# A change to a kernel

A Trainium2 kernel in raw Bass. Each change is traced through the code before it is run; then its result is given, and at the end why.

## The inputs

From the reference program:

~~~python
D_MODEL = 1024
BATCH = 1
SEQ = 512
DEPTH = 1
FOURIER_GROUPS = 4
FOURIER_WIDTH = D_MODEL // 2
FOURIER_GROUP_DIM = FOURIER_WIDTH // FOURIER_GROUPS
MLA_HEADS = 8
QK_NOPE_DIM = 64
QK_ROPE_DIM = 32
V_HEAD_DIM = (D_MODEL // 2) // MLA_HEADS
Q_LORA_RANK = 384
KV_LORA_RANK = 256
Q_BLOCK = 128
ROPE_THETA = 10000.0
D_FF = 2816
NORM_EPS = 1e-6
N_ADA = 9
W_IN_COLS = FOURIER_WIDTH + Q_LORA_RANK + KV_LORA_RANK + QK_ROPE_DIM + 2 * D_MODEL
SPLIT_1 = FOURIER_WIDTH
SPLIT_2 = SPLIT_1 + Q_LORA_RANK
SPLIT_3 = SPLIT_2 + KV_LORA_RANK
SPLIT_4 = SPLIT_3 + QK_ROPE_DIM
HEAD_DIM = 64
NSA_HEADS = 8
NSA_KV = 2
DSA_HEADS = 8
IDX_HEADS = 4
IDX_DIM = 64
CMP_LEN = 32
CMP_STRIDE = 16
CMP_HIDDEN = 2 * HEAD_DIM
SLC_LEN = 64
SLC_TOPN = 16
WIN = 512
DSA_TOPK = 256
D_FF_2 = 4 * D_MODEL
D_MIX = (NSA_HEADS + DSA_HEADS) * HEAD_DIM
EPS = 1e-6
SLC_Q_BLOCK = 16
NEG = -1e30
NSA_COLS = [NSA_HEADS * HEAD_DIM] + [NSA_KV * HEAD_DIM] * 6 + [NSA_HEADS * 3]
D_IN = sum(IN_COLS)
def setup_inputs(seed=0):
    out = dict(first_inputs(seed))
    for name, value in second_inputs(seed + 1).items():
        if name != "x":
            out[name + "_2"] = value
    return out
def setup_inputs(seed=0):
    import zlib
    import numpy as np
    out = dict(_drawn_inputs(seed))
    spreads = {}
    factors = {'ada_b': 4.127,
     'ffn1_norm': 8.0,
     'mix_norm': 8.0,
     'q_norm': 8.0,
     'w_q_up': 8.0,
     'kv_norm': 8.0,
     'w_kv_up': 4.817,
     'w_mla_out': 4.517,
     'ffn2_norm': 8.0,
     'b_ada_2': 3.469,
     'g_pre_mix_2': 4.467,
     'g_post_mix_2': 8.0,
     'g_pre_ffn_2': 8.0,
     'g_post_ffn_2': 8.0,
     'cmp_pe_k_2': 8.0,
     'cmp_pe_v_2': 56.514,
     'cmp_w1_k_2': 3.105,
     'cmp_w2_k_2': 3.165}
    for name, (base, spread) in spreads.items():
        noise = np.random.default_rng([zlib.crc32(name.encode()), seed]).standard_normal(out[name].shape)
        drawn = base * np.exp(spread * noise) if base else spread * noise
        out[name] = __import__('jax').numpy.asarray(drawn.astype(out[name].dtype))
    for name, factor in factors.items():
        out[name] = (out[name] * factor).astype(out[name].dtype)
    return out
~~~

## The kernel

This version passes the check below. Parts that the changes do not touch are left out, as marked.

~~~python
from contextlib import ExitStack
import numpy as np
import concourse.bass as bass
from concourse import mybir
F32 = mybir.dt.float32
F32R = mybir.dt.float32r
I32 = mybir.dt.int32
ALU = mybir.AluOpType
ACT = mybir.ActivationFunctionType
AX = mybir.AxisListType.X
P = 128
D = 1024
T = 512
NC = D // P
NQ = T // P
# ... lines 16 to 20 left out
NSA_HEADS, NSA_KV, HD = 8, 2, 64
# ... lines 22 to 32 left out
PT_SLOT = 3 * PT_ROW + 512
# ... lines 34 to 61 left out
ADA_1 = 9 * D // 256
ADA_STEPS = ADA_1 + 6 * D // 256
# ... lines 64 to 69 left out
V_FFN1, V_MIX, V_FFN2, V_FINAL, V_QN, V_KVN, V_ADA1 = 0, 8, 16, 24, 32, 35, 37
V_ADA2, V_PREMIX, V_POSTMIX, V_PREFFN, V_POSTFFN = 128, 176, 184, 192, 200
V_PE = 256
A_FFN1, A_MIX, A_FFN2, A_PREMIX, A_POSTMIX, A_PREFFN, A_POSTFFN, A_G1, A_G3 = range(0, 72, 8)
X_INIT, X_F1A, X_F1B, X_MIX, X_F2A, X_F2B, X_FINAL, X_ATT, X_END = range(0, 72, 8)
def constants():
# ... lines 76 to 86 left out
    for qc in range(NQ):
# ... lines 88 to 101 left out
def build(nc, a, out):
# ... lines 103 to 111 left out
    def sem(name):
        return ctx.enter_context(nc.semaphore(name))
# ... lines 114 to 116 left out
    xT = place("xT", [P, NC, T])
    h_hi = place("h_hi", [P, NC, T], F32R)
    h_lo = place("h_lo", [P, NC, T], F32R)
    tt = place("tt", [P, 2, T])
    sq = place("sq", [P, 2, T])
    rb = place("rb", [P, T])
    sq_sum = place("sq_sum", [P, T])
    std = place("std", [P, T])
    ones = place("ones", [P, P])
    kst = place("kst", [P, K_COLS])
    vec = place("vec", [P, 320])
    mod = place("mod", [P, 120])
    fac = place("fac", [P, 72])
    cT = place("cT", [P, 2, NC])
    eps, free, tiny = vec[:, 110:112], vec[:, 112:120], vec[:, 120:121]
    gain2 = vec[:, 208:216]
# ... lines 133 to 138 left out
    x_nat = place("x_nat", [P, NQ, D], at=at(0))
# ... lines 140 to 152 left out
    sq_sum2 = place("sq_sum2", [P, T], at=at(88))
    u_hi = place("u_hi", [P, 4, T], F32R, at=at(46))
    u_lo = place("u_lo", [P, 4, T], F32R, at=at(54))
    a_hi = place("a_hi", [P, NQ, 4, 256], F32R, at=at(62))
# ... lines 157 to 160 left out
    v_all = place("v_all", [P, NQ, T], at=at(78))
    tab1 = place("tab1", [P, 2, T], at=at(36))
    rp_raw1 = place("rp_raw1", [P, 2, T], at=at(40))
    o_nat1 = place("o_nat1", [P, NQ, MLA_HEADS * V_DIM], at=at(16))
# ... lines 165 to 173 left out
    v2 = place("v2", [P, NQ, 320], at=at(26))
# ... lines 175 to 186 left out
    gsig = place("gsig", [P, NQ, 24], at=at(14))
    wsc = place("wsc", [P, NQ, 4], at=at(14.5))
# ... lines 189 to 204 left out
    y2 = place("y2", [P, NC, T], at=at(64))
    small1 = place("small1", [P, 64], at=at(90))
    sg3 = place("sg3", [P, 4, T], at=at(80))
    o_nat = place("o_nat", [P, NQ, D], at=at(0))
    pos1 = place("pos1", [P, T], I32, at=at(44))
    pos2 = place("pos2", [P, T], I32, at=at(86))
    ps = ctx.enter_context(nc.psum_tensor("ps", [P, 8, 512], F32))
    B_ADA, B_NORM, B_NORM2 = 4, 5, 6
# ... lines 213 to 215 left out
    raw_in = [sem("raw_in0"), sem("raw_in1")]
    hi_done = sem("hi_done")
    split_done = sem("split_done")
    tile_used = sem("tile_used")
    x_in = [sem(f"x_in{j}") for j in range(4)]
    kst_in, vec_in, pos_in, w2_in = sem("kst_in"), sem("vec_in"), sem("pos_in"), sem("w2_in")
    set_up = sem("set_up")
    x_tr, vec_tr, vec_ready, c_ready = sem("x_tr"), sem("vec_tr"), sem("vec_ready"), sem("c_ready")
    ada_in = [sem("ada_in0"), sem("ada_in1")]
    ada_summed, ada_mm, mod_read = sem("ada_summed"), sem("ada_mm"), sem("mod_read")
    dve_step = sem("dve_step")
    x_ready, y_ready = sem("x_ready"), sem("y_ready")
# ... lines 228 to 233 stand in the diff
    f3 = {s: sem(f"ffn3_{s}") for s in ("relu", "sq", "hid")}
    win_mm, win_hi, win_free = sem("win_mm"), sem("win_hi"), sem("win_free")
    ang, sin_done = sem("ang"), sem("sin_done")
    rp_mm, rp_raw, rp_rot, rp_out = sem("rp_mm"), sem("rp_raw"), sem("rp_rot"), sem("rp_out")
    kv_mm, kv_ev, kr_copied = sem("kv_mm"), sem("kv_ev"), sem("kr_copied")
    at_s, at_nm, at_exp, at_tr, at_ev, at_pv, at_o, at_pt = (sem(f"at_{s}") for s in ("s", "nm", "exp", "tr", "ev", "pv", "o", "pt"))
    pr_inv, pr_p, pr_pv, pr_o = (sem(f"pair_{s}") for s in ("inv", "p", "pv", "o"))
    o_hi_done, o_lo_done = sem("o_hi_done"), sem("o_lo_done")
    gate_mm, gate_done, yb_mm, yb_read, yb_sum, yb_hi, yb_lo = (
        sem(s) for s in ("gate_mm", "gate_done", "yb_mm", "yb_read", "yb_sum", "yb_hi", "yb_lo"))
    wo_mm = sem("wo_mm")
    nat_mm, nat_sig, nat_ev = sem("nat_mm"), sem("nat_sig"), sem("nat_ev")
    ix_mm, ix_relu, ix_acc = sem("ix_mm"), sem("ix_relu"), sem("ix_acc")
    vc_ev, blk_t, blk_hi_done, blk_lo_done = sem("vc_ev"), sem("blk_t"), sem("blk_hi_done"), sem("blk_lo_done")
    blk_same = sem("blk_same")
    cm_o, cm_o_ev = sem("cmp_o"), sem("cmp_o_ev")
    cm_hid, cm_hid_ev = sem("cm_hid"), sem("cm_hid_ev")
    cm_raw, cm_pe, cm_kv, cm_kv_ev = sem("cm_raw"), sem("cm_pe"), sem("cm_kv"), sem("cm_kv_ev")
    cm_s, cm_sub, cm_exp, cm_p, cm_tr, cm_ev = (sem(f"cmp_{s}") for s in ("s", "sub", "exp", "p", "tr", "ev"))
    out_tr, out_ev, out_done = sem("out_tr"), sem("out_ev"), sem("out_done")
    wo2_mm = sem("wo2_mm")
# ... lines 255 to 260 stand in the diff
    def last_added(i):
        return added(i, NC - 2 if i in DIRECT else ON_DVE - 1)
    block = ctx.enter_context(nc.Block())
    def start_ada(q):
        return ada_more[:, q - 2] if 2 <= q < 7 else ada[:, q % 2]
    def w2d(w):
        return w.rearrange("o (k p) m -> p (o k) m", p=P)
    def tile_plan():
        t = {}
        w_in, w_in2 = w2d(a["w_in"]), w2d(a["w_in_2"])
        def whole(src):
            return [(src, 0, src.shape[2], 0, 0)], src.shape[1], src.shape[2]
        for j, (c0, n) in enumerate(((IN_Q, 256), (IN_Q + 256, 256), (IN_KV + P, P + ROPE_1), (0, 256), (256, 256))):
# ... lines 274 to 289 left out
        def parts(*names):
            loads, c = [], 0
            for name, n in names:
                first = I2[name] if isinstance(name, str) else I2[name[0]] + name[1]
                loads.append((w_in2[:, :, first:first + n], c, n, 0, 0))
# ... lines 295 to 335 left out
    def signal(ins, s, i, per, tiles=1):
        ins.then_inc(tile_used, tiles) if i % per == per - 1 else ins.then_inc(s, 1)
# ... lines 338 to 352 left out
    def _(sp):
# ... lines 354 to 373 left out
        def load_gu(n0, i, w, it0, u, first=False):
            if not first:
# ... lines 376 to 382 left out
        for i in range(2):
            halves, gate_w, up_w, down_w = ffn_tiles(i)
            for half, (n0, it0, iters) in enumerate(halves):
                i0 = 0
                s0 = (ADA_START, ADA_START + 16, 38, 50)[2 * i + half]
                if n0 == 0:
                    sp.wait_ge(c_in, 32)
                    sp.wait_ge(vec_in, 16 * N_VEC)
                    for q, s in enumerate(START_STEPS):
# ... lines 392 to 395 left out
                        if q in (1, 5):
                            load_gu(0, 0, (gate_w, up_w)[q == 5], 0, int(q == 5), first=True)
# ... lines 398 to 442 left out
    def mla_units():
        return [dict(q=(lambda h, qc: q_all[:, h, P * qc:P * qc + P]), k=(lambda h, n: k_all[:, h, 0:n]), h=h,
                     width=lambda qc: T, mask=None, gate=None, scale=QK ** -0.5,
# ... lines 446 to 487 left out
    def turned(t):
        first = PT_SLOT * (2 * (t // 8 % 2) + t % 2)
        return lambda a, n: pt2[:, first + a:first + a + n]
# ... lines 491 to 493 left out
    pt = sq
# ... lines 495 to 503 left out
    def _(pool):
        def split(n, kc, cols, i=0, per=0, first=False, rows=P, between=lambda q: None):
# ... lines 506 to 510 left out
            elif n in (W_QD[0], W_CMP[1]):
                pool.wait_ge(tile_used, n - 2)
            elif n == W_OUT2:
                pool.wait_ge(tile_used, n)
            elif n in W_NAT:
                pool.wait_ge(tile_used, W_IN2)
            elif n in (W_IN2 + 4, W_IN2 + 5):
                pool.wait_ge(tile_used, n - 3)
            elif not first:
                pool.wait_ge(tile_used, i * per + (n - 1))
            pool.tensor_tensor(hi[:, 0:8], src[:, 0:8], ones[:, 0:8], ALU.mult)
# ... lines 522 to 536 left out
        for i in range(2):
            for n0, it0, iters in ffn_tiles(i)[0]:
                if n0 == 0:
                    pool.wait_ge(set_up, 1)
                    split(0, NC, 256, first=True)
                    split(1, NC, 256, first=True)
# ... lines 543 to 573 left out
    def _(pe):
# ... lines 575 to 582 left out
                    middle()
                last = mm3(o, wh[:, k, c0:c0 + m], wl[:, k, c0:c0 + m], xh[:, k0 + k], xl[:, k0 + k],
                           start and k == 0, stop and k == kc - 1)
            return last
        def pair_of_groups(banks, n, h_ready, first_done=None):
            wh, wl = slot(w_hi, n, NC, 256), slot(w_lo, n, NC, 256)
            for k in range(NC):
                pe.wait_ge(h_lo_done, h_ready + k + 1)
                for m in range(2):
                    c = slice(P * m, P * m + P)
                    last = mm3(ps[:, banks[m]], wh[:, k, c], wl[:, k, c], h_hi[:, k], h_lo[:, k], k == 0, k == NC - 1)
                    if first_done is not None and k == NC - 1 and m == 0:
                        last.then_inc(first_done, 1)
# ... lines 596 to 615 stand in the diff
                last = pe.matmul(ps[:, B_NORM2], ones[:], sq[:, m % 2], start=False, stop=m == NC - 1)
            last.then_inc(f_sum, 1)
        def ada_mm_step(s, i=0, per=0, col=None):
            pe.wait_ge(ada_summed, i * per + (s + 1 - ROWS))
            for half in range(2):
                c = 2 * s + half
                o = ps[:, B_ADA, c:c + 1] if per == 0 else ps[:, B_ADA, bass.ds(i * (2 * per) + c, 1)]
                last = pe.matmul(o, ada_sum[:, s % 2, P * half:P * half + P], ones[:, 0:1], start=True, stop=True)
            last.then_inc(ada_mm, 1)
        pe.wait_ge(id_in, 16)
        for m in range(NC):
            if m % 2 == 0:
                pe.wait_ge(x_in[m // 2], 16)
            if m >= 4:
                pe.wait_ge(x_ready, X_INIT + m - 3)
            for c in range(NQ):
                last = pe.transpose(ps[:, m % 4, P * c:P * c + P], x_nat[:, c, P * m:P * m + P], ident)
            last.then_inc(x_tr, 1)
        pe.wait_ge(vec_in, 16 * N_VEC)
        pe.transpose(ps[:, B_NORM2, 0:109], vnat[0:109, 0, :], ident[0:109, 0:109])
        pe.transpose(ps[:, B_NORM2, 128:208], vnat[0:80, 1, :], ident[0:80, 0:80])
        for j in range(2):
            last = pe.transpose(ps[:, B_NORM2, V_PE + 32 * j:V_PE + 32 * j + 32], pe_nat[:, j, :], ident[0:32, 0:32])
# ... lines 639 to 649 left out
        def start_columns(pair):
            if pair:
                pe.wait_ge(mod_read, pair)
            for q, ready in ((0, row_ready), (1, ada_summed)):
                pe.wait_ge(ready, pair + 1)
                rows = slice(0, (1, P)[q])
                for half in range(2):
                    c = 2 * START_STEPS[2 * pair + q] + half
                    last = pe.matmul(ps[:, B_ADA, c:c + 1], ada_sum[rows, q, P * half:P * half + P], ones[rows, 0:1],
# ... lines 659 to 692 left out
        def run_ffn(i):
            f = ffn[i]
            halves = ffn_tiles(i)[0]
            for half, (n0, it0, iters) in enumerate(halves):
# ... lines 697 to 699 left out
                first = i == 0 and half == 0
                if first:
                    gate_up(0, 0, 0, tiles=(1,))
                with pe.Fori(int(first), iters) as it:
# ... lines 704 to 739 left out
        for i, (b, s) in enumerate(((B_NORM, sq_sum), (B_NORM2, sq_sum2))):
            pe.wait_ge(l_acc, (3, 5)[i])
            pe.matmul(ps[:, b], ones[:], s[:], start=True, stop=True).then_inc(l_sum, 1)
# ... lines 743 to 755 left out
        for j in range(2):
            pe.wait_ge(split_done, W_DFT_S + j + 1)
            th, tl = slot(w_hi, W_DFT_S + j, 4, T), slot(w_lo, W_DFT_S + j, 4, T)
            for gr in range(4):
                if j == 0:
                    pe.wait_ge(win_free, 15 + gr)
                for c in range(NQ):
                    lo = (a_lo_0, a_lo_1)[c // 2][:, c % 2, gr, P * j:P * j + P]
                    last = mm3(ps[:, (g + gr) % 4], a_hi[:, c, gr, P * j:P * j + P], lo, th[:, c], tl[:, c],
                               j == 0 and c == 0, j == 1 and c == NQ - 1)
                if j == 1:
                    signal(last, win_mm, gr, 4)
                elif gr == 3:
                    last.then_inc(tile_used, 1)
        g += 4
        for j in range(2):
# ... lines 772 to 774 left out
            for first in (0, 2):
                pe.wait_ge(win_free, g - 2)
                for k in range(4):
                    if j == 0 and first == 0 and k >= 2:
                        pe.wait_ge(win_free, 19 + k)
                    for m in (first, first + 1):
                        c = slice(P * m, P * m + P)
                        last = mm3(ps[:, (g + m - first) % 4], wh[:, k, c], wl[:, k, c], u_hi[:, k], u_lo[:, k], k == 0, k == 3)
# ... lines 783 to 812 left out
        for c in range(NQ):
# ... lines 814 to 819 left out
            signal(last, kv_mm, i, MLA_HEADS + NQ)
        def attention(att):
# ... lines 822 to 830 left out
            def transposes(t):
# ... lines 832 to 835 left out
                for c in range(x["width"](qc) // P):
                    last = pe.transpose(ps[:, B_T[t % 2], P * c:P * c + P],
                                        att["p"][:, t % 3, P * c:P * c + P], ident)
# ... lines 839 to 850 left out
            def turn_pair(u):
# ... lines 852 to 858 left out
                for qc in range(NQ):
                    last = pe.transpose(ps[:, B_PAIR, P * qc:P * qc + P],
                                        att["o"][:, qc, x["col"] - HD:x["col"] + HD], ident)
# ... lines 862 to 872 left out
        pe.wait_ge(kv_ev, MLA_HEADS + NQ)
# ... lines 874 to 898 left out
                if k == NC - 1:
                    signal(last, wo_mm, i, 2)
        for i in range(2, 8):
            n = W_OUT + i // 2
            if i % 2 == 0:
                pe.wait_ge(split_done, n + 1)
            pe.wait_ge(yb_read, 5 + i) if i < 4 else pe.wait_ge(x_ready, X_MIX + i - 3)
            signal(group(ps[:, i % 4], n, NC, 256, P * (i % 2), P, h_hi, h_lo), wo_mm, i, 2)
        norm_sum(2)
        run_ffn(1)
        norm_sum(N_FINAL_PRE)
        final_sum()
        r = [0]
# ... lines 912 to 918 stand in the diff
            r[0] += 1
        def next_tile(n):
            pe.wait_ge(split_done, n + 1)
        n = W_IN2
        next_tile(n)
        pe.wait_ge(rp_raw, 9)
        signal(pair_of_groups((1, 0), n, 24, rp_mm), rp_mm, 1, 2)
        r[0] = 2
        n = W_IN2 + 1
        next_tile(n)
        for c in range(2):
            proj(n, c)
        def natural(c):
# ... lines 932 to 934 left out
            o = ps[:, 6 + c % 2, 0:NAT].rearrange("p (u m) -> p u m", u=2)
            for k in range(NC):
                th, tl = (t[:, :, NAT // 2 * k:NAT // 2 * k + NAT // 2] for t in (nat_hi, nat_lo))
                last = mm3(o, h_hi[:, k, s], h_lo[:, k, s], th, tl, k == 0, k == NC - 1)
            signal(last, nat_mm, c, NQ, tiles=2)
        def index_scores(i):
            if i == 0:
                pe.wait_ge(rp_out, 9 + 4)
            else:
                pe.wait_ge(ix_relu, 2 * i)
            qc = 1 + i // 2
            w = P * (qc + 1)
            for side in range(2):
                pe.matmul(ps[:, 4 + side, 0:w], half_of(qi, side, i % 2)[:, P * qc:P * qc + P], half_of(ki, side)[:, 0:w],
                          start=True, stop=True).then_inc(ix_mm, 1)
        next_tile(W_NAT[1])
        natural(0)
        natural(1)
        natural(2)
        index_scores(0)
        natural(3)
        index_scores(1)
        for j in range(2):
            next_tile(W_IN2 + 4 + j)
            for c in range(2):
                proj(W_IN2 + 4 + j, c)
                index_scores(2 + 2 * j + c)
        n = W_IN2 + 6
        next_tile(n)
        proj(n, 0)
        pe.wait_ge(nat_ev, NQ)
        group(ps[:, 6], n, NC, 256, P, P, h_hi, h_lo).then_inc(tile_used, 1)
# ... lines 967 to 978 left out
        def hidden_turn(j):
# ... lines 980 to 982 left out
            pe.transpose(ps[:, (4, 5)[j], 0:66], hid_nat[:, j], ident[0:66, 0:66]).then_inc(cm_hid, 1)
# ... lines 984 to 999 left out
        for qc in range(NQ):
# ... lines 1001 to 1017 left out
        def pair_transposes(s):
            for t in (2 * s, 2 * s + 1):
# ... lines 1020 to 1024 left out
                for c in range(s % 4 + 1):
                    last = pe.transpose(ps[:, B_T2[t % 2], P * c:P * c + P], p2[:, (t + 4) % P_SLOTS, P * c:P * c + P], ident)
# ... lines 1027 to 1047 left out
        def turn_compressed():
            pe.wait_ge(cm_sub, 2)
            for b in range(2):
                pe.wait_ge(cm_p, b + 1)
                for gr in range(2):
                    for q in range(2):
                        last = pe.transpose(ps[:, 4 + 2 * b, P * (2 * gr + q):P * (2 * gr + q) + P],
                                            cs[:, b, P * (2 * q + gr):P * (2 * q + gr) + P], ident)
# ... lines 1056 to 1102 left out
        norm_sum(6)
        for m in range(NC):
            pe.wait_ge(x_ready, X_END + m + 1)
            if m >= 4:
                pe.wait_ge(out_ev, m - 3)
            for c in range(NQ):
                last = pe.transpose(ps[:, m % 4, P * c:P * c + P], xT[:, m, P * c:P * c + P], ident)
            last.then_inc(out_tr, 1)
    def norm_squares(act, i, ready, first, src, chunks=range(NC)):
        for m in chunks:
            act.wait_ge(ready, first + m + 1)
            if m >= 2:
                act.wait_ge(n_acc, added(i, m - 2))
            elif i:
                act.wait_ge(n_acc, last_added(i - 1))
            act.activation(sq[:, m % 2], src[:, m], ACT.Square).then_inc(n_sq, 1)
    def norm_root(act, i):
# ... lines 1120 to 1126 stand in the diff
            act.wait_ge(h_t, 8 * i + m + 1)
            act.activation(h_hi[:, m], tt[:, m % 2], ACT.Identity, bias=mod[:, shift + m:shift + m + 1]).then_inc(h_hi_done, 1)
    @block.scalar
    def _(act):
        def rows(v, lo, n, r, c=0):
            src = v.rearrange("o (m p) -> (o m) p", p=P) if len(v.shape) == 2 else v.rearrange("(m p) -> m p", p=P)
            act.dma_start(vnat[r:r + n, c, :], src[lo:lo + n]).then_inc(vec_in, 16)
        for j, name in enumerate(("c", "c_2")):
            act.dma_start(cT[:, j, :], a[name].rearrange("o (p j) -> p (o j)", j=NC)).then_inc(c_in, 16)
        for name, n, r in (("ffn1_norm", 8, V_FFN1), ("mix_norm", 8, V_MIX), ("ffn2_norm", 8, V_FFN2),
                           ("final_norm", 8, V_FINAL), ("q_norm", 3, V_QN), ("kv_norm", 2, V_KVN), ("ada_b", 72, V_ADA1)):
            rows(a[name], 0, n, r)
        for name, n, r in (("b_ada_2", 48, V_ADA2), ("g_pre_mix_2", 8, V_PREMIX), ("g_post_mix_2", 8, V_POSTMIX),
# ... lines 1140 to 1147 left out
        norm_squares(act, 0, x_ready, X_INIT, xT)
        for pair in range(4):
# ... lines 1150 to 1155 left out
            mod_high(act, 0, 0, chunks=(2 * pair, 2 * pair + 1))
        def run_ffn(i):
# ... lines 1158 to 1164 left out
            if i == 0:
                norm_squares(act, 1, x_ready, X_F1B, xT)
            else:
                norm_squares(act, 3, x_ready, X_F2B, xT, chunks=range(4))
                sines(tab2, 1)
                norm_squares(act, 3, x_ready, X_F2B, xT, chunks=range(4, NC))
        run_ffn(0)
        norm_root(act, 1)
        mod_high(act, 1, 24)
        for j in range(5):
            act.wait_ge(win_free, j + 1)
            act.wait_ge(l_acc, j - 1) if j >= 2 else act.wait_ge(n_sum, 2)
            act.activation(sq[:, j % 2], lat[:, j], ACT.Square).then_inc(l_sq, 1)
# ... lines 1178 to 1185 left out
        for i, (b, dst, n) in enumerate(((B_NORM, std, Q_RANK), (B_NORM2, rb, KV_RANK))):
            act.wait_ge(l_sum, i + 1)
            act.wait_ge(h_lo_done, 16)
            act.activation(dst[:], ps[:, b], ACT.Sqrt, scale=1.0 / n, bias=eps[:, 0:1]).then_inc(l_std, 1)
        for j in range(5):
            act.wait_ge(l_t, j + 1)
            act.copy(ln_hi[:, j], tt[:, j % 2]).then_inc(l_hi_done, 1)
        act.wait_ge(l_t, 5)
        act.dma_start(pos1[:], a["positions"].broadcast_to([P, T])).then_inc(pos_in, 16)
# ... lines 1195 to 1198 left out
        def sines(tab, src):
            b = src
            act.wait_ge(ang, 2 * b + 1)
            act.activation(tab[:, 0], tt[:, 0], ACT.Sin, scale=0.5).then_inc(sin_done, 1)
            act.wait_ge(ang, 2 * b + 2)
            act.activation(tab[:, 1], tt[:, 1], ACT.Sin, scale=-0.5, bias=eps[:, 1:2]).then_inc(sin_done, 1)
# ... lines 1205 to 1214 left out
        for i in range(MLA_HEADS + NQ):
            wait_product(act, kv_mm, i, MLA_HEADS + NQ, W_KVUP)
# ... lines 1217 to 1220 left out
        def attention(att, oh):
            units, t0, u0, p, small = (att[k] for k in ("units", "t0", "u0", "p", "small"))
            steps = 4 * len(units)
            def exps(t):
# ... lines 1225 to 1232 left out
                act.activation(p[:, t % 3, 0:w], src, ACT.Exp, bias=small[:, 8 + t % 8:9 + t % 8], scale=x["scale"],
# ... lines 1234 to 1252 left out
                    out_high(t // 4 - 2)
        act.wait_ge(l_lo_done, 5)
        attention(ATT, o_hi)
        for i in range(16):
            wait_product(act, gate_mm, i, 2, W_GATE)
            act.activation(gate[:, i], ps[:, i % 4], ACT.Sigmoid).then_inc(gate_done, 1)
        for i in range(8):
            act.wait_ge(yb_sum, i + 1)
            act.copy(h_hi[:, i], tt[:, i % 2]).then_inc(yb_hi, 1)
        norm_squares(act, 2, x_ready, X_MIX, xT)
        norm_root(act, 2)
        mod_high(act, 2, 48)
# ... lines 1265 to 1273 stand in the diff
            b = (9 + i) % 2
            act.copy(rp_raw2[:, b], ps[:, raw_bank(i)]).then_inc(rp_raw, 1)
            for lo in (0, HD):
                first, second = slice(lo, lo + 32), slice(lo + 32, lo + HD)
                act.activation(ps[first, 2 + b], ps[second, raw_bank(i)], ACT.Identity, scale=-1.0)
                last = act.copy(ps[second, 2 + b], ps[first, raw_bank(i)])
            last.then_inc(rp_rot, 1)
        for i in range(4):
            raw_copy(i)
        def gate_branches(c):
            wait_product(act, nat_mm, c, NQ, W_NAT[0], tiles=2)
            act.activation(gsig[:, c, :], ps[:, 6 + c % 2, 256:280], ACT.Sigmoid).then_inc(nat_sig, 1)
# ... lines 1286 to 1303 left out
        def blocks_high(j):
# ... lines 1305 to 1310 left out
            for rows, odd in ((lower, 0), (upper, 1)):
                first = V_PE + 32 * j + odd
                last = act.copy(blk[rows, :, T:T + 32:2], vec[rows, first:first + 31:2].unsqueeze(1).broadcast_to([HD, NSA_KV, 16]))
# ... lines 1314 to 1320 left out
        def gelu(j):
# ... lines 1322 to 1327 left out
            else:
                dst = hid_v[:, :, :, 0:N_CMP]
                src = src.unsqueeze(2).broadcast_to([P, NSA_KV, 4, N_CMP])
# ... lines 1331 to 1342 left out
        for b in range(2):
            act.wait_ge(cm_sub, b + 1)
            act.activation(cs[:, b], cs[:, b], ACT.Exp, scale=HD ** -0.5).then_inc(cm_exp, 1)
# ... lines 1346 to 1358 left out
        def pair_exp(t):
            w = P * (t // 2 % 4 + 1)
            act.wait_ge(at_nm, PAIR_T0 + t + 1)
            act.activation(p2[:, (t + 4) % P_SLOTS, 0:w], p2[:, (t + 4) % P_SLOTS, 0:w], ACT.Exp, bias=small2[:, 8 + t % 8:9 + t % 8], scale=-1.0,
# ... lines 1363 to 1374 left out
        norm_squares(act, 4, y_ready, 0, y2)
        norm_root(act, 4)
        norm_squares(act, 5, x_ready, X_ATT, xT)
        norm_root(act, 5)
        mod_high(act, 4, 72 + 24)
        for half in range(2):
            n0 = W_FFN3 + 16 * half
            with act.Fori(0, 4) as it:
                for j in range(4):
                    u, m = j // 2, j % 2
                    act.wait_ge(tile_used, it * 2 + (n0 + u + 1))
                    act.wait_ge(f3["sq"], it * 4 + (16 * half + START))
                    act.activation(sg3[:, j], ps[:, j], ACT.Relu).then_inc(f3["relu"], 1)
        norm_squares(act, 6, y_ready, 16, y2)
        norm_root(act, 6)
        for m in range(NC):
            act.wait_ge(out_tr, m + 1)
            act.copy(o_nat[:, :, P * m:P * m + P], ps[:, m % 4].rearrange("p (c d) -> p c d", c=NQ)).then_inc(out_ev, 1)
    @block.vector
    def _(dve):
        count = [0]
        def step(ins):
            count[0] = count[0] + 1
            ins.then_inc(dve_step, 1)
            dve.wait_ge(dve_step, count[0])
        def column(t, c):
            return t[:, c:c + 1]
        step(dve.memset(eps[:, 0:1], EPS))
        step(dve.memset(eps[:, 1:2], float(np.pi / 2)))
        step(dve.memset(tiny[:], EPS * EPS))
        dve.memset(ones[:], 1.0).then_inc(set_up, 1)
        for k, s in enumerate([f[name] for f in ffn for name in ("silu", "hid")] + [f3[name] for name in ("relu", "sq", "hid")]):
            dve.memset(free[:, k:k + 1], 0.0).then_inc(s, START)
        def norm_add(i, m):
            dve.wait_ge(n_sq, 8 * i + m + 1)
            src = sq[:, m % 2]
            if m == 0:
                if i:
                    dve.wait_ge(n_sum, i)
                    dve.wait_ge(n_acc, last_added(i - 1))
                if i == N_FINAL_PRE:
                    step(dve.tensor_scalar(sq_sum2[:], src, column(gain2, 0), None, ALU.mult))
                dve.tensor_copy(sq_sum[:], src).then_inc(n_acc, 1)
            else:
                dve.wait_ge(n_acc, added(i, m - 1))
                if i == N_FINAL_PRE:
                    step(dve.scalar_tensor_tensor(sq_sum2[:], src, column(gain2, m), sq_sum2[:], ALU.mult, ALU.add))
# ... lines 1422 to 1428 stand in the diff
                if m < NC:
                    chunk(m)
                if 1 <= m <= ON_DVE and i not in DIRECT:
                    norm_add(i, m - 1)
        def modulated(i, factor, shift, chunks=range(NC)):
            for m in [*chunks, None]:
# ... lines 1435 to 1442 stand in the diff
                    dve.wait_ge(h_t, 8 * i + k + 1)
                    dve.scalar_tensor_tensor(h_lo[:, k], tt[:, k % 2], column(mod, shift + k), h_hi[:, k].bitcast(F32),
                                             ALU.add, ALU.subtract).then_inc(h_lo_done, 1)
        def weighted_sum(dst, w, c):
            step(dve.tensor_scalar(dst, w[:, 0], cT[:, c, 0:1], None, ALU.mult))
            for j in range(1, NC):
                ins = dve.scalar_tensor_tensor(dst, w[:, j], cT[:, c, j:j + 1], dst, ALU.mult, ALU.add)
                if j < NC - 1:
                    step(ins)
            ins.then_inc(ada_summed, 1)
        def ada_step(s, i=0, per=0):
            b = s % 2
            dve.wait_ge(ada_in[b], i * (8 * per) + 16 * ((s - ADA_START) // 2 + 1))
            dve.wait_ge(ada_mm, i * per + (s - 1))
            weighted_sum(ada_sum[:, b], ada[:, b], 0 if s < ADA_1 else 1)
        def copy_x(m):
            dve.wait_ge(x_tr, m + 1)
            dve.tensor_copy(xT[:, m], ps[:, m % 4]).then_inc(x_ready, 1)
        chunks_then_add(0, copy_x)
        dve.wait_ge(vec_tr, 1)
        for lo, hi in ((0, 109), (128, 208), (256, 320)):
            ins = dve.tensor_copy(vec[:, lo:hi], ps[:, B_NORM2, lo:hi])
        ins.then_inc(vec_ready, 1)
        dve.wait_ge(vec_ready, 1)
        def read_mod(lo, hi, bias, steps_done):
            dve.wait_ge(ada_mm, steps_done)
            dve.tensor_tensor(mod[:, lo:hi], ps[:, B_ADA, lo:hi], vec[:, bias:bias + hi - lo], ALU.add).then_inc(mod_read, 1)
# ... lines 1470 to 1472 left out
        def gained(dst, scale_at, gain):
            step(dve.scalar_tensor_tensor(fac[:, dst:dst + 8], mod[:, scale_at:scale_at + 8], 1.0, vec[:, gain:gain + 8],
                                          ALU.add, ALU.mult))
        for pair in range(4):
# ... lines 1477 to 1483 left out
            if pair == 0:
                norm_inverse(0)
            dve.wait_ge(ada_mm, 2 * pair + 2)
            m2, p2v, v2v = (t.rearrange("p (a b) -> p a b", a=2)[:, :, c]
                            for t in (mod[:, 0:16], ps[:, B_ADA, 0:16], vec[:, V_ADA1:V_ADA1 + 16]))
# ... lines 1489 to 1491 left out
            step(dve.scalar_tensor_tensor(fac[:, A_FFN1 + c.start:A_FFN1 + c.stop], mod[:, 8 + c.start:8 + c.stop], 1.0,
                                          vec[:, V_FFN1 + c.start:V_FFN1 + c.stop], ALU.add, ALU.mult))
            modulated(0, A_FFN1, 0, chunks=(c.start, c.start + 1))
        def add_product(bank, m, factor):
            dve.scalar_tensor_tensor(xT[:, m], ps[:, bank], column(fac, factor + m), xT[:, m],
                                     ALU.mult, ALU.add).then_inc(x_ready, 1)
        def run_ffn(i):
            f = ffn[i]
            for half, (n0, it0, iters) in enumerate(ffn_tiles(i)[0]):
# ... lines 1501 to 1503 left out
                with dve.Fori(0, iters) as it:
# ... lines 1505 to 1507 left out
                    for m in range(2):
# ... lines 1509 to 1512 left out
                        step(dve.tensor_tensor(tt[:, m], sg[:, m], ps[:, 2 + m], ALU.mult))
                        step(dve.tensor_copy(g_hi[:, bass.ds(k, 1)], tt[:, m:m + 1]))
                        dve.tensor_tensor(g_lo[:, bass.ds(k, 1)], tt[:, m:m + 1], g_hi[:, bass.ds(k, 1)].bitcast(F32),
                                          ALU.subtract).then_inc(f["hid"], 1)
                count[0] = start + per * iters
                if i == 0 and half == 0:
                    read_mod(16, 40, V_ADA1 + 16, ADA_START + 12)
                    step(dve.tensor_scalar(fac[:, A_G1:A_G1 + 8], mod[:, 16:24], 0.5, None, ALU.mult))
# ... lines 1521 to 1541 left out
        step(dve.tensor_tensor(gain2[:], vec[:, V_FINAL:V_FINAL + 8], vec[:, V_FINAL:V_FINAL + 8], ALU.mult))
        step(dve.tensor_scalar(gain2[:], gain2[:], EPS, None, ALU.add))
# ... lines 1544 to 1548 left out
        step(dve.tensor_scalar(fac[:, A_G3:A_G3 + 8], mod[:, 64:72], 0.5, None, ALU.mult))
        norm_inverse(1)
        modulated(1, A_MIX, 24)
# ... lines 1552 to 1556 left out
        for j in range(5):
            dve.wait_ge(l_sq, j + 1)
            s = sq_sum if j < 3 else sq_sum2
            if j in (0, 3):
                dve.wait_ge(n_sum, 2)
                dve.tensor_copy(s[:], sq[:, j % 2]).then_inc(l_acc, 1)
            else:
                dve.wait_ge(l_acc, j)
                dve.tensor_tensor(s[:], s[:], sq[:, j % 2], ALU.add).then_inc(l_acc, 1)
# ... lines 1566 to 1574 left out
        for i, dst in enumerate((std, rb)):
            dve.wait_ge(l_std, i + 1)
            dve.reciprocal(dst[:], dst[:]).then_inc(l_rb, 1)
        dve.wait_ge(l_rb, 2)
        for j in range(6):
            if j < 5:
                if j >= 2:
                    dve.wait_ge(l_lo_done, j - 1)
                dve.scalar_tensor_tensor(tt[:, j % 2], lat[:, j], column(vec, V_QN + j), (std if j < 3 else rb)[:],
                                         ALU.mult, ALU.mult).then_inc(l_t, 1)
            if j >= 1:
# ... lines 1586 to 1588 left out
                dve.tensor_tensor(ln_lo[:, k], tt[:, k % 2], ln_hi[:, k].bitcast(F32), ALU.subtract).then_inc(l_lo_done, 1)
# ... lines 1590 to 1592 left out
        def angles_turns(b, pos):
            freq = column(kst, K_FREQ + b)
# ... lines 1595 to 1597 left out
            step(dve.tensor_copy(tt[:, 0], pos))
            step(dve.tensor_scalar(tt[:, 0], tt[:, 0], freq, None, ALU.mult))
            magic = 1.5 * 2.0 ** 23
            step(dve.tensor_scalar(tt[:, 1], tt[:, 0], float(1 / (2 * np.pi)), magic, ALU.mult, ALU.add))
            step(dve.tensor_scalar(tt[:, 1], tt[:, 1], -magic, None, ALU.add))
        def angles_rest(b):
# ... lines 1604 to 1606 left out
            for c in (c1, c2, c3):
                step(dve.scalar_tensor_tensor(tt[:, 0], tt[:, 1], -c, tt[:, 0], ALU.mult, ALU.add))
            dve.tensor_scalar(tt[:, 0], tt[:, 0], 1.0, None, ALU.mult).then_inc(ang, 1)
            dve.wait_ge(ang, 2 * b + 1)
            dve.scalar_tensor_tensor(tt[:, 1], tt[:, 0], -1.0, tt[:, 0], ALU.mult, ALU.max).then_inc(ang, 1)
        def angles_tables(b, tab):
            dve.wait_ge(sin_done, 2 * b + 2)
            step(dve.scalar_tensor_tensor(tt[:, 0], tab[:, 0], 2.0, tab[:, 1], ALU.mult, ALU.mult))
            step(dve.scalar_tensor_tensor(tt[:, 1], tab[:, 0], -2.0, tab[:, 0], ALU.mult, ALU.mult))
            step(dve.tensor_scalar(tab[:, 0], tt[:, 1], 1.0, None, ALU.add))
            step(dve.tensor_copy(tab[:, 1], tt[:, 0]))
# ... lines 1618 to 1629 left out
        def rotate(r, rows, src, tab, dst):
            dve.wait_ge(rp_raw, r + 1)
            dve.wait_ge(rp_out, r)
            step(dve.tensor_tensor(tt[0:rows, 0], src[0:rows, r % 2], tab[0:rows, 0], ALU.mult))
            dve.wait_ge(rp_rot, r + 1)
            step(dve.tensor_tensor(tt[0:rows, 1], ps[0:rows, 2 + r % 2], tab[0:rows, 1], ALU.mult))
            dve.tensor_tensor(dst, tt[0:rows, 0], tt[0:rows, 1], ALU.add).then_inc(rp_out, 1)
# ... lines 1637 to 1642 left out
        def attention(att, oh, ol, between=None):
            units, t0, u0, p, small = (att[k] for k in ("units", "t0", "u0", "p", "small"))
            steps = 4 * len(units)
            def maxima(t):
# ... lines 1647 to 1653 left out
                else:
                    if t >= 3:
                        dve.wait_ge(at_tr, t0 + t - 2)
                    step(dve.tensor_tensor_reduce(out=p[:, t % 3, 0:w], in0=s, in1=x["mask"](qc), scale=1.0, scalar=-3e38,
                                                  op0=ALU.add, op1=ALU.max, accum_out=mx))
                dve.tensor_scalar(small[:, 8 + t % 8:9 + t % 8], mx, -x["scale"], None, ALU.mult).then_inc(at_nm, 1)
            def normalised(u):
# ... lines 1661 to 1663 left out
                step(dve.reciprocal(rs, small[:, 16 + 4 * (u % 4):20 + 4 * (u % 4)]))
                if x["gate"] is not None:
                    step(dve.tensor_tensor(rs, rs, x["gate"].rearrange("p q o -> p (q o)"), ALU.mult))
                src = ps[:, B_O[u % 2]].rearrange("p (q d) -> p q d", q=NQ)[:, :, x["at"]:x["at"] + HD]
                rs_all = rs.unsqueeze(2).broadcast_to([P, NQ, HD])
# ... lines 1669 to 1691 left out
        for m in range(NC + 1):
            if m < NC:
# ... lines 1694 to 1699 left out
                dve.tensor_tensor(tt[:, m % 2], gate[:, m], ya[:, m], ALU.add).then_inc(yb_sum, 1)
            if m >= 1:
                k = m - 1
                dve.wait_ge(yb_hi, k + 1)
                dve.wait_ge(yb_sum, k + 1)
                dve.tensor_tensor(h_lo[:, k], tt[:, k % 2], h_hi[:, k].bitcast(F32), ALU.subtract).then_inc(yb_lo, 1)
        def mix_out(m):
            wait_product(dve, wo_mm, m, 2, W_OUT)
            dve.scalar_tensor_tensor(xT[:, m], ps[:, m % 4], column(mod, 40 + m), xT[:, m],
                                     ALU.mult, ALU.add).then_inc(x_ready, 1)
        chunks_then_add(2, mix_out)
        norm_inverse(2)
        modulated(2, A_FFN2, 48)
        run_ffn(1)
        read_mod(2 * ADA_STEPS_1, 120, V_ADA2 + 2 * ADA_STEPS_1 - 72, ADA_STEPS)
        gained(A_PREMIX, 72 + 8, V_PREMIX)
        gained(A_PREFFN, 72 + 32, V_PREFFN)
        for dst, g, v in ((A_POSTMIX, 72 + 16, V_POSTMIX), (A_POSTFFN, 72 + 40, V_POSTFFN)):
            step(dve.tensor_tensor(fac[:, dst:dst + 8], mod[:, g:g + 8], vec[:, v:v + 8], ALU.mult))
        step(dve.tensor_tensor(fac[:, A_PREMIX:A_PREMIX + 8], fac[:, A_PREMIX:A_PREMIX + 8], vec[:, V_FINAL:V_FINAL + 8], ALU.mult))
        norm_inverse(N_FINAL_PRE)
        modulated(3, A_PREMIX, 72)
        dve.wait_ge(h_lo_done, 32)
        def rotate2(i, dst):
            rotate(9 + i, P, rp_raw2, tab2, dst)
        def final_inverse():
            dve.wait_ge(f_std, 1)
            dve.reciprocal(sq_sum[:], sq_sum[:]).then_inc(f_inv, 1)
            dve.wait_ge(f_inv, 1)
        for t in (kc, vc):
            step(dve.memset(t[:, T:T + CMP_STRIDE], 0.0))
        step(dve.memset(hid_k[:], 0.0))
        step(dve.memset(hid_v[:], 0.0))
        step(dve.memset(blk[:, :, T:T + 32], 0.0))
        rotate2(0, qi[:, 0])
        rotate2(1, qi[:, 1])
        final_inverse()
        rotate2(2, kd[:])
        rotate2(3, ki[:])
        def final_norm(m):
            dve.scalar_tensor_tensor(xT[:, m], xT[:, m], column(vec, V_FINAL + m), sq_sum[:],
# ... lines 1741 to 1799 left out
        dve.wait_ge(nat_ev, NQ)
# ... lines 1801 to 1820 left out
        def per_head(col):
            return c8[:, col, :].unsqueeze(2).broadcast_to([P, 16, 32])
        def heads(t):
            return t.rearrange("p (h n) -> p h n", n=32)
        def cmp_scores(b):
            s = cs[:, b]
            dve.wait_ge(cm_s, 1)
            mask = kst[:, K_CADD + 64 * b:K_CADD + 64 * b + 64].rearrange("p (q n) -> p q n", n=32).unsqueeze(2).broadcast_to([P, 2, 4, 32])
            for gr in range(2):
                ins = dve.tensor_tensor(s.rearrange("p (q g h n) -> p q g h n", q=2, g=2, n=32)[:, :, gr],
                                        ps[:, 4 + 2 * gr, 256 * b:256 * b + 256].rearrange("p (q h n) -> p q h n", q=2, n=32),
                                        mask, ALU.add)
            step(ins)
            step(dve.tensor_reduce(c8[:, b, :], heads(s), AX, ALU.max))
            dve.tensor_tensor(heads(s), heads(s), per_head(b), ALU.subtract).then_inc(cm_sub, 1)
        def cmp_probs(b):
# ... lines 1837 to 1839 left out
            step(dve.reciprocal(c8[:, 2 + b, :], c8[:, 2 + b, :]))
# ... lines 1841 to 1843 left out
            if b == 0:
                none = kst[:, K_CMUL:K_CMUL + 32].unsqueeze(1).broadcast_to([P, 8, 32])
# ... lines 1846 to 1862 left out
        def pair_maxima(t):
# ... lines 1864 to 1868 left out
            dve.tensor_tensor_reduce(out=p2[:, (t + 4) % P_SLOTS, 0:w], in0=ps[:, B_S2[t % 4], 0:w], in1=x["mask"](qc), scale=-HD ** -0.5,
                                     scalar=3e38, op0=ALU.add, op1=ALU.min,
                                     accum_out=small2[:, 8 + t % 8:9 + t % 8]).then_inc(at_nm, 1)
        def pair_inverse(s):
            dve.wait_ge(at_exp, PAIR_T0 + 2 * s + 2)
            c = 2 * s % 16
            dve.reciprocal(small2[:, 32 + c:34 + c], small2[:, 16 + c:18 + c]).then_inc(pr_inv, 1)
# ... lines 1876 to 1882 left out
                pair_inverse(s - 1)
            if s == 1:
                rotate2(14, qd[:, 3])
            c = finished_at(s)
            if c is not None:
                dve.wait_ge(o_hi_done, PAIR_C0 + c + 1)
                dve.tensor_tensor(h_lo[:, c], ps[:, B_O[c % 2]], h_hi[:, c].bitcast(F32), ALU.subtract).then_inc(o_lo_done, 1)
            if 4 <= s < 32 and s % 4 < 3:
                select(1)
        def out2(m):
            wait_product(dve, wo2_mm, m, 2, W_OUT2)
            dve.tensor_copy(y2[:, m], ps[:, m % 4]).then_inc(y_ready, 1)
        def add_normed(factor, first):
# ... lines 1896 to 1903 stand in the diff
        dve.wait_ge(y_ready, 8)
        dve.wait_ge(x_ready, X_ATT)
        chunks_then_add(5, add_normed(A_POSTMIX, X_ATT))
        norm_inverse(5)
        modulated(4, A_PREFFN, 72 + 24)
        for half in range(2):
            n0 = W_FFN3 + 16 * half
            start = count[0]
            with dve.Fori(0, 4) as it:
                count[0] = it * 4 + start
                for j in range(4):
                    k = 4 * it + j
                    dve.wait_ge(f3["relu"], it * 4 + (16 * half + j + 1 + START))
                    dve.wait_ge(f3["hid"], it * 4 + (16 * half + j + START))
                    dve.tensor_tensor(tt[:, j % 2], sg3[:, j], sg3[:, j], ALU.mult).then_inc(f3["sq"], 1)
                    dve.wait_ge(f3["sq"], it * 4 + (16 * half + j + 1 + START))
                    step(dve.tensor_copy(g_hi[:, bass.ds(k, 1)], tt[:, j % 2:j % 2 + 1]))
                    dve.tensor_tensor(g_lo[:, bass.ds(k, 1)], tt[:, j % 2:j % 2 + 1], g_hi[:, bass.ds(k, 1)].bitcast(F32),
# ... lines 1922 to 1924 left out
            def down(m):
                dve.wait_ge(tile_used, n1 + 2 * (m // 2) + 2)
                if half == 0:
                    dve.tensor_copy(y2[:, m], ps[:, m % 4]).then_inc(y_ready, 1)
                else:
                    dve.tensor_tensor(y2[:, m], y2[:, m], ps[:, m % 4], ALU.add).then_inc(y_ready, 1)
# ... lines 1931 to 1936 left out
        norm_inverse(6)
        dve.wait_ge(y_ready, 24)
        for m in range(NC):
            add_normed(A_POSTFFN, X_END)(m)
    ctx.close()
def make(nc, arrays):
    handles = {name: nc.dram_tensor(f"in_{name}", list(v.shape), mybir.dt.from_np(v.dtype), kind="ExternalInput").ap()
               for name, v in arrays.items()}
    out = nc.dram_tensor("out_x", [1, T, D], F32, kind="ExternalOutput").ap()
# ... lines 1946 to 1955 left out
~~~

## The check

Each version is built for the chip and then run in the instruction-level simulator with its race detector on. The run must end, and the outputs must be finite and agree with the reference within bounds. A version can fail by a data race, a semaphore race, a deadlock, NaN or inf, wrong values, a read of memory that it has not written, or a refusal by the build. The simulator fills memory that was never written with NaN and refuses most reads of bytes that still belong to an earlier tile.

## Change 1, to the kernel above

~~~diff
--- before.py
+++ after.py
@@ -228,6 +228,7 @@
     n_sq, n_acc, n_sum, n_std, n_rb = (sem(f"norm_{s}") for s in ("sq", "acc", "sum", "std", "rb"))
     l_sq, l_acc, l_sum, l_std, l_rb = (sem(f"lat_{s}") for s in ("sq", "acc", "sum", "std", "rb"))
     h_t, h_hi_done, h_lo_done = sem("h_t"), sem("h_hi_done"), sem("h_lo_done")
+    n_inv, n_row = sem("norm_inv"), sem("norm_row")
     f_sum, f_std, f_inv = sem("final_sum"), sem("final_std"), sem("final_inv")
     l_t, l_hi_done, l_lo_done = sem("l_t"), sem("l_hi_done"), sem("l_lo_done")
     ffn = [{s: sem(f"ffn{i}_{s}") for s in ("silu", "hid")} for i in (1, 2)]
@@ -255,6 +256,7 @@
     ident = kst[:, K_ID:K_ID + P]
     N_FINAL_PRE = 3
     DIRECT = (5,)
+    NORM_OF = (0, 1, 2, 3, 5)
     ON_DVE = NC - 2
     def added(i, m):
         return sum(NC - 1 if k in DIRECT else ON_DVE for k in range(i)) + m + 1
@@ -596,20 +598,35 @@
             return last
         def norm_sum(i):
             if i:
-                pe.wait_ge(n_std, i)
+                pe.wait_ge(n_rb, i)
+            def by_token(src, weight, first, last):
+                for c in range(NQ):
+                    ins = pe.matmul(ps[:, B_NORM, c:c + 1], src[:, P * c:P * c + P], weight, start=first and c == 0,
+                                    stop=last and c == NQ - 1)
+                return ins
             if i in DIRECT:
                 for m in range(NC):
                     pe.wait_ge(n_sq, 8 * i + m + 1)
-                    last = pe.matmul(ps[:, B_NORM], ones[:], sq[:, m % 2], start=m == 0, stop=m == NC - 1)
-                    last.then_inc(n_acc if m < NC - 1 else n_sum, 1)
-                return
-            pe.wait_ge(n_acc, last_added(i))
-            pe.matmul(ps[:, B_NORM], ones[:], (sq_sum2 if i == N_FINAL_PRE else sq_sum)[:], start=True, stop=False)
-            for m in range(ON_DVE, NC):
-                pe.wait_ge(n_sq, 8 * i + m + 1)
-                weight = gain2[:, m:m + 1].broadcast_to([P, P]) if i == N_FINAL_PRE else ones[:]
-                last = pe.matmul(ps[:, B_NORM], weight, sq[:, m % 2], start=False, stop=m == NC - 1)
-            last.then_inc(n_sum, 1)
+                    by_token(sq[:, m % 2], ones[:, 0:1], m == 0, m == NC - 1).then_inc(n_acc if m < NC - 1 else n_sum, 1)
+            elif i == 0:
+                pe.wait_ge(n_acc, last_added(i))
+                pe.matmul(ps[:, B_NORM], ones[:], sq_sum[:], start=True, stop=False)
+                for m in range(ON_DVE, NC):
+                    pe.wait_ge(n_sq, 8 * i + m + 1)
+                    last = pe.matmul(ps[:, B_NORM], ones[:], sq[:, m % 2], start=False, stop=m == NC - 1)
+                last.then_inc(n_sum, 1)
+            else:
+                pe.wait_ge(n_acc, last_added(i))
+                by_token(sq_sum2 if i == N_FINAL_PRE else sq_sum, ones[:, 0:1], True, False)
+                for m in range(ON_DVE, NC):
+                    pe.wait_ge(n_sq, 8 * i + m + 1)
+                    last = by_token(sq[:, m % 2], gain2[:, m:m + 1] if i == N_FINAL_PRE else ones[:, 0:1], False, m == NC - 1)
+                last.then_inc(n_sum, 1)
+            if i:
+                pe.wait_ge(n_inv, i)
+                for c in range(NQ):
+                    last = pe.transpose(ps[:, B_NORM, P * c:P * c + P], std[:, 8 + c:9 + c].broadcast_to([P, P]), ident)
+                last.then_inc(n_row, 1)
         def final_sum():
             pe.matmul(ps[:, B_NORM2], ones[:], sq_sum[:], start=True, stop=False)
             for m in range(ON_DVE, NC):
@@ -912,7 +929,7 @@
         def proj(n, half, middle=None):
             i = 9 + r[0]
             if r[0] in (2, 3):
-                pe.wait_ge(n_std, N_FINAL_PRE + 1)
+                pe.wait_ge(n_rb, N_FINAL_PRE + 1)
             else:
                 pe.wait_ge(rp_rot, i - 1)
             signal(group(ps[:, raw_bank(r[0])], n, NC, 256, P * half, P, h_hi, h_lo, middle=middle), rp_mm, half, 2)
@@ -1120,7 +1137,8 @@
         act.wait_ge(n_sum, i + 1)
         if i:
             act.wait_ge(n_rb, i)
-        act.activation(std[:], ps[:, B_NORM], ACT.Sqrt, scale=1.0 / D,
+        w = NQ if i else T
+        act.activation(std[:, 0:w], ps[:, B_NORM, 0:w], ACT.Sqrt, scale=1.0 / D,
                        bias=(tiny if i == N_FINAL_PRE else eps)[:, 0:1]).then_inc(n_std, 1)
     def mod_high(act, i, shift, chunks=range(NC)):
         for m in chunks:
@@ -1265,9 +1283,9 @@
         act.dma_start(pos2[:], a["positions_2"].broadcast_to([P, T])).then_inc(pos_in, 16)
         run_ffn(1)
         norm_root(act, N_FINAL_PRE)
+        mod_high(act, 3, 72)
         act.wait_ge(f_sum, 1)
         act.activation(sq_sum[:], ps[:, B_NORM2], ACT.Sqrt, scale=1.0 / D, bias=eps[:, 0:1]).then_inc(f_std, 1)
-        mod_high(act, 3, 72)
         def raw_copy(i):
             wait_rot2(act, i)
             act.wait_ge(rp_out, 9 + i - 1)
@@ -1422,7 +1440,14 @@
                 dve.tensor_tensor(sq_sum[:], sq_sum[:], src, ALU.add).then_inc(n_acc, 1)
         def norm_inverse(i):
             dve.wait_ge(n_std, i + 1)
-            dve.reciprocal(rb[:], std[:]).then_inc(n_rb, 1)
+            if i == 0:
+                dve.reciprocal(rb[:], std[:]).then_inc(n_rb, 1)
+                dve.wait_ge(n_rb, i + 1)
+            else:
+                dve.reciprocal(std[:, 8:8 + NQ], std[:, 0:NQ]).then_inc(n_inv, 1)
+                dve.wait_ge(n_row, i)
+        def keep_inverse(i):
+            dve.tensor_copy(rb[:], ps[:, B_NORM]).then_inc(n_rb, 1)
             dve.wait_ge(n_rb, i + 1)
         def chunks_then_add(i, chunk):
             for m in range(NC + 1):
@@ -1435,8 +1460,11 @@
                 if m is not None:
                     if m >= 2:
                         dve.wait_ge(h_lo_done, 8 * i + m - 1)
-                    dve.scalar_tensor_tensor(tt[:, m % 2], xT[:, m], column(fac, factor + m), rb[:],
+                    first = i > 0 and m == 0
+                    dve.scalar_tensor_tensor(tt[:, m % 2], xT[:, m], column(fac, factor + m), ps[:, B_NORM] if first else rb[:],
                                              ALU.mult, ALU.mult).then_inc(h_t, 1)
+                    if first:
+                        keep_inverse(NORM_OF[i])
                 if m != chunks[0]:
                     k = chunks[-1] if m is None else m - 1
                     dve.wait_ge(h_hi_done, 8 * i + k + 1)
@@ -1896,8 +1924,11 @@
             def chunk(m):
                 if m:
                     dve.wait_ge(x_ready, first + m)
-                step(dve.scalar_tensor_tensor(tt[:, m % 2], y2[:, m], column(fac, factor + m), rb[:], ALU.mult, ALU.mult))
+                inverse = ps[:, B_NORM] if m == 0 or first == X_END else rb[:]
+                step(dve.scalar_tensor_tensor(tt[:, m % 2], y2[:, m], column(fac, factor + m), inverse, ALU.mult, ALU.mult))
                 dve.tensor_tensor(xT[:, m], xT[:, m], tt[:, m % 2], ALU.add).then_inc(x_ready, 1)
+                if m == 0 and first != X_END:
+                    keep_inverse(4)
             return chunk
         chunks_then_add(4, out2)
         norm_inverse(4)
~~~

### Trace

1. The hunks in order.
- New semaphores `n_inv`, `n_row`; new tuple `NORM_OF = (0, 1, 2, 3, 5)`.
- `norm_sum`: first wait moves from `n_std` to `n_rb`. For i>0 the square sums go to four columns of bank 5 (`B_NORM`), token on the partition. Then PE waits `n_inv` and transposes broadcast columns of `std[:, 8:12]` back over bank 5, and increments `n_row`.
- `proj`: for `r[0]` 2 and 3 the wait becomes `n_rb` ≥ 4.
- `norm_root`: width 4 instead of 512 for i>0.
- ACT: `mod_high(act, 3, 72)` moves ahead of the `f_sum` wait.
- `norm_inverse`: [P,4] reciprocal into `std[:, 8:12]`, then a wait on `n_row`. New `keep_inverse` copies bank 5 to `rb`, incrementing `n_rb`.
- `modulated` and `add_normed`: chunk 0 reads the inverse from PSUM, later chunks from `rb`; the `X_END` call reads PSUM throughout.

2. Arithmetic of `by_token`. `pe.matmul(ps[:, B_NORM, c:c + 1], src[:, P * c:P * c + P], weight, ...)` has lhsT [P,128] and rhs [P,1], so out[t] = sum over p of src[p, 128c+t]·w[p]. `ada_mm_step` uses the same operand form with `ones[:, 0:1]`. For i=3 the weights are `gain2[:, m:m + 1]` for m=6,7, and ones on the already weighted `sq_sum2`; this equals the old sum. ACT then gives `std[t, c]`.

3. Do the flags lose a column? Start is true only at `first and c == 0`. That matmul writes all 128 partitions, so it clears the bits of bank 5 in all four quadrants. Columns 1, 2 and 3 find clear bits and overwrite; at m=6 and m=7 start is false and all four bits are set, so they add. The Trainium skill's PSUM page states this idiom for groups on disjoint columns: only the first matmul in the bank × quadrant carries the clear. In the DIRECT case (i=5) start is at m=0, c=0 only. Sums are right.

4. Transposes. `std[:, 8 + c:9 + c].broadcast_to([P, P])` has in[p, m] = inv of token 128c+p; its transpose has out[m, n] = inv of token 128c+n on every partition. Four of them fill 512 columns, the shape `rb` had. A step-0 [P,P] PE operand already stood in the old code as `gain2[:, m:m+1].broadcast_to([P, P])`, though the transpose builder's body is not printed. Each transpose may clear bits, not data, so the earlier 128 columns remain.

5. Semaphore counts. `norm_inverse(1..6)` gives `n_inv` 1 to 6, matched by `pe.wait_ge(n_inv, i)`; PE gives `n_row` 1 to 6, matched by `dve.wait_ge(n_row, i)`. `n_rb`: norm 0 gives 1; `modulated(1)`, `(2)`, `(3)` give 2, 3, 4; `add_normed(A_POSTMIX, X_ATT)` at m=0 gives 5; `modulated(4)` has `NORM_OF[4]` = 5 and gives 6. Each `keep_inverse(i)` waits i+1, which fits. Norm 6 gives no `n_rb`; the printed waits ask at most 6 (`norm_sum(6)`, `norm_root(6)`). Each of these three has one incrementing engine.

6. Can the new PE stall close a cycle? For i=1, PE waits for DVE's `norm_inverse(1)`, which needs `n_std` 2 from ACT, which needs `n_sum` 2, incremented by PE before the stall. Could DVE's `read_mod` before that inverse need an Ada step PE has not issued? Mod columns up to 72 need the 36 steps of `ADA_1`, and `s0` puts the steps from `ADA_START` up to 37 in the two halves of FFN 0, after the `START_STEPS` and before this norm. For i=3 `read_mod(..., ADA_STEPS)` needs 60 steps, carried by FFN 1 from 38 on; PE's `run_ffn(1)` precedes `norm_sum(N_FINAL_PRE)`. For i=5 DVE runs `chunks_then_add(5, ...)` and then the inverse, with no later PE result asked. For i=6, PE's output transposes come after and feed only ACT. No cycle appears.

7. The moved `mod_high(act, 3, 72)`. It waits `h_t` 25 to 32 from DVE's `modulated(3)`, which waits `n_row` 3; PE's row transposes precede `final_sum`. DVE's `final_inverse` waits `f_std` after two rotations, whose `rp_raw` comes from `raw_copy`. ACT issues the `f_std` activation before `raw_copy(0)`, and `f_sum` does not depend on h. The order is live. `final_sum` reads `sq_sum`, and ACT overwrites it only past `f_sum`, as before.

8. Who may write bank 5 while DVE still reads it? In `modulated`, the m=0 product reads it, then `keep_inverse` reads it and waits `n_rb`; the first `h_lo_done` increment comes later still. Any PE work that waits `h_lo_done` for that norm therefore follows both reads. `l_sum` writes `B_NORM` only after `l_acc` 3, which DVE issues after all of `modulated(1)`. `proj` for r=2,3 waits `n_rb` 4. `final_sum` writes bank 6. `norm_sum(5)` waits `n_rb` 5, after the X_ATT chunk's stepped product and copy. After norm 6 the printed PE work is `ps[:, m % 4]`, banks 0 to 3. PE lines 697-739 and 1056-1102 are left out; nothing printed there touches bank 5.

9. Is the m=0 product complete, not just issued, when `n_rb` rises? Suppose PE used `n_rb` alone: `proj` r=2 does. It also follows `pair_of_groups`, which waits `h_lo_done` 32, hence `h_t` 25. In `norm_sum(2)` and later norms, `norm_sum(5)` apart, whole phases lie between. In `add_normed` the product is under `step`, so it has completed.

10. `std` and `rb` hazards. ACT rewrites `std[:, 0:4]` after `n_rb` ≥ i, which follows DVE's reciprocal through `n_row`. DVE rewrites `std[:, 8:12]` only after the prior `n_row`, so PE has read it. MLA's ACT writes of whole `std` and `rb` wait `h_lo_done` 16, past PE's transposes and DVE's uses of `rb`. At i=1, `std[:, 8:12]` held norm 0's values, read before `n_rb` 1. The bytes PE reads are always written first: reciprocal `.then_inc(n_inv, 1)`, then PE's wait.

11. `sq` reuse after DIRECT: `last_added(5)` covers only m=6, but ACT has waited `n_sum` 6 in `norm_root(5)`, which m=7's last column increments. The slot is free.

12. Operand rules: the product takes `y2` or `xT` from SBUF and only `ps[:, B_NORM]` from PSUM, one PSUM tensor input; the copy is PSUM to SBUF; no GpSimd touches PSUM. ACT reads bank 5 before `n_std`, and PE rewrites it after `n_inv`, so there is no collision.

13. Weighing: no failure was found on the printed lines. The riskiest access is DVE's read of bank 5 at chunk 0, closed before by `dve.wait_ge(n_row, i)` and after by `n_rb` with `h_lo_done`. Residual doubt lies in the left-out PE lines and in how the builder takes a broadcast transpose input. The forecast is a pass.

Verdict before the run: it passes the check (chance of passing: 86 in 100).

### Result

The version failed with a data race.

~~~text
PsumBankConflict: PSUM bank conflict (core 0): PE WRITE(ps) and the earlier Activation READ(ps) both use PSUM bank 6, partitions 0-31, and nothing orders them: the earlier instruction is Activation instruction #283 and engine PE is only synchronized with Activation instructions through #282.
Prior Instruction I-8453 : ACT Activation wait:S[final_sum]>=1 out=[dt.float32@sq_sum_58_set:[[512, 128], [1, 512]]] in=[dt.float32@ps_set+3072:[[4096, 128], [1, 512]], dt.float32@vec_62_set+110:[[320, 128], [1, 1]], 0.0009765625, 0] func=ActivationFunctionType.Sqrt  update:S[final_std]++1
Current Instruction I-5424 :  PE Matmult wait:S[split_done]>=107 out=[dt.float32@ps_set+3072:[[4096, 128], [1, 348]]] in=[dt.float32r@nat_hi_110_set:[[2784, 128], [1392, 2], [1, 174]], dt.float32r@h_hi_53_set:[[4096, 128], [1, 128]]] start_tensor_calc=True stop_tensor_calc=False tile_size=(128, 128) tile_position=(0, 0) 
~~~

## Trying a fix

PE instruction I-5424 writes bank 6 unordered after ACT instruction #283 (I-8453), whose `f_std` square root reads `ps[:, B_NORM2]`, also bank 6. PE has seen ACT only through #282. The output width 348 and operand `nat_hi` identify `natural(0)`, writing `ps[:, 6 + c % 2, ...]`. Before the change the root preceded `mod_high(act, 3, 72)`; PE's wait for `h_lo_done` 32 in `pair_of_groups` thus covered it through `h_hi_done`. The moved `mod_high` puts the root after the last `h_hi_done` increment, and neither `n_rb` nor `split_done` covers it. The repair must order the root before PE's next bank 6 write. A PE wait for `f_std` before `natural(0)` does this and keeps the move; later writes, including the `group(ps[:, 6], ...)` one, follow in PE's order.

~~~diff
--- before.py
+++ after.py
@@ -966,4 +966,5 @@
                           start=True, stop=True).then_inc(ix_mm, 1)
         next_tile(W_NAT[1])
+        pe.wait_ge(f_std, 1)
         natural(0)
         natural(1)
~~~

`f_std` rises once, when the ACT read of bank 6 completes, so the wait orders that read before `natural(0)`. No cycle arises: the root needs `f_sum`, issued earlier by PE, and `mod_high` needs only DVE's `modulated(3)`, whose `n_row` also precedes. The count of 1 has no second incrementer. The remaining risk is a later fault in the left-out lines or in norms 4 to 6, which this run may not have reached; it is moderate. Chance of passing: 87 in 100.

The patched version passed the check.

The run confirms the cause and passes with norms 4 to 6 included; the patched version was not run on a chip. One wait cures the fault and keeps every line of the change; `natural(0)` only regains an order it had before. No other printed place needs it. "After the last `h_hi_done` increment" holds for norm 3 only: `mod_high(act, 4, 72 + 24)` increments it later.

## Why change 1 failed

The deciding rule comes from the message and from the Trainium skill's PSUM page: a TensorE write and a ScalarE read of one bank × quadrant must be ordered, or they can collide. Before the change, the read's place ahead of `mod_high` on ACT's queue gave that order.

On a chip nothing enforces the order, though PE has two whole `proj` products to do first, so actual overlap looks unlikely (not run).

The trace in hindsight. Step 7 went wrong. It tested the moved `mod_high(act, 3, 72)` only for deadlock ("The order is live") and for the overwriting of `sq_sum`. It never asked which later waits had relied on the `f_std` activation standing before `mod_high`.

Step 8 asked "Who may write bank 5" and dismissed the other bank with "`final_sum` writes bank 6", without finding bank 6's reader and next writer. The printed `o = ps[:, 6 + c % 2, 0:NAT]` gives that writer. From `pair_of_groups((1, 0), n, 24, rp_mm)` to `natural(0)` the failing version shows no printed wait on `f_std`, nor on anything after it on ACT. `index_scores(0)`, which waits `rp_out`, comes only after `natural(2)`. The patched version puts the missing wait there.

Step 8 also left out two printed writers of bank 5: `index_scores` writes `ps[:, 4 + side, 0:w]`, and `hidden_turn` writes `ps[:, (4, 5)[j], 0:66]`. Both stand behind `h_lo_done` 32 in PE's order, so they follow norm 3's reads; the calls of `hidden_turn` are on left-out lines. Step 12's "no collision" covered bank 5 alone.

Step 13 then called DVE's read of bank 5 the riskiest access, placed the residual doubt in left-out lines and the broadcast transpose input, and forecast a pass. The read and the write that collided are both on printed lines.

To carry over. When a PSUM access is moved later on its engine's queue past an instruction whose increment other engines wait on, find the next access of that bank × quadrant by each other engine, read or write, and check that its waits still reach the moved access.
